# A change to a kernel

A Trainium2 kernel in raw Bass. Each change is traced through the code before it is run; then its result is given, and at the end why.

## The inputs

From the reference program:

~~~python
D_MODEL = 1024
BATCH = 1
SEQ = 1024
DEPTH = 1
GLA_HEADS = 4
GLA_DK = 64
GLA_DV = 128
GLA_KEY_W = GLA_HEADS * GLA_DK
GLA_VAL_W = GLA_HEADS * GLA_DV
GLA_GATE_RANK = 16
GLA_GATE_NORMALIZER = 16.0
GLA_CHUNK = 64
POOL_GROUPS = 4
POOL_WINDOWS = (2, 4, 8, 16)
POOL_W = D_MODEL // 2
POOL_GW = POOL_W // POOL_GROUPS
IN_WIDTHS = (GLA_KEY_W, GLA_KEY_W, GLA_VAL_W, GLA_VAL_W, GLA_GATE_RANK, POOL_W, D_MODEL, D_MODEL)
D_IN = sum(IN_WIDTHS)
N_GROUPS = 4
EXPERTS_PER_GROUP = 8
N_EXPERTS = N_GROUPS * EXPERTS_PER_GROUP
TOP_K_IN_GROUP = 2
D_EXPERT = 256
MOE_BLOCK = 128
NORM_EPS = 1e-6
MIX_WIDTH = D_MODEL
CONV_WIDTH = MIX_WIDTH // 2
ATTN_HEADS = 8
HEAD_DIM = (MIX_WIDTH - CONV_WIDTH) // ATTN_HEADS
ATTN_WIDTH = ATTN_HEADS * HEAD_DIM
CONV_K = 3
DILATED_CONFIGS = ((128, 1), (512, 4), (2048, 16))
Q_BLOCK = 128
NUM_BUCKETS = 32
MAX_DISTANCE = 1024
EPS = 1e-6
NEG = -1e30
_drawn_inputs = setup_inputs
def setup_inputs(seed=0):
    out = dict(first_inputs(seed))
    for name, value in second_inputs(seed + 1).items():
        if name != "x":
            out[name + "_2"] = value
    return out
def setup_inputs(seed=0):
    import zlib
    import numpy as np
    out = dict(_drawn_inputs(seed))
    spreads = {}
    factors = {'b_router_group': 7.763,
     'b_router_expert': 3.416,
     'conv_b_2': 8.0,
     'q_norm_w_2': 8.0,
     'k_norm_w_2': 8.0,
     'rel_bias_2': 3.091}
    for name, (base, spread) in spreads.items():
        noise = np.random.default_rng([zlib.crc32(name.encode()), seed]).standard_normal(out[name].shape)
        drawn = base * np.exp(spread * noise) if base else spread * noise
        out[name] = __import__('jax').numpy.asarray(drawn.astype(out[name].dtype))
    for name, factor in factors.items():
        out[name] = (out[name] * factor).astype(out[name].dtype)
    return out
~~~

## The kernel

This version passes the check below. Parts that the changes do not touch are left out, as marked.

~~~python
import numpy as np
import concourse.bass as bass
from concourse import mybir
F32 = mybir.dt.float32
F32R = mybir.dt.float32r
BF16 = mybir.dt.bfloat16
I32 = mybir.dt.int32
U32 = mybir.dt.uint32
ALU = mybir.AluOpType
ACTF = mybir.ActivationFunctionType
AX_X = mybir.AxisListType.X
P = 128
T = 1024
D = 1024
NT = T // P
KC = D // P
EPS = 1e-6
NEG = -1e30
NE = 32
NOV = 15
ROWS = (NE + NOV) * P
NGA = 384
NGB = 512
KB = 1024
# ... lines 25 to 47 left out
    def bucket(rel):
        n = np.abs(rel)
        nf = np.maximum(n, 1).astype(np.float32)
        large = 8 + (np.log(nf / np.float32(8)) / np.float32(np.log(1024 / 8)) * np.float32(8)).astype(np.int32)
        return np.where(rel > 0, 16, 0) + np.where(n < 8, n, np.minimum(large, 15))
# ... lines 53 to 62 left out
class Sem:
    def __init__(self, nc, name):
        self.s = nc.alloc_semaphore(name)
        self.n = 0
class Build:
    def __init__(self, nc):
        self.nc = nc
        self.pe, self.act, self.dve, self.pool, self.sp = nc.tensor, nc.scalar, nc.vector, nc.gpsimd, nc.sync
        self.engines = [self.pe, self.act, self.dve, self.pool, self.sp]
        self.sem = {k: Sem(nc, "s_" + k) for k in ("pe", "act", "dve", "pool")}
        self.memo = {}
        self.dsem = {}
        self.base = (nc.sbuf_base + 31) // 32 * 32
        self.psum = nc.alloc_psum_tensor("ps", [P, 8, 512], F32)
        self.free = [[] for _ in range(8)]
        self.nbank = 0
        self.kept = set()
    def sb(self, name, shape, dt, off):
        return self.nc.alloc_sbuf_tensor_at(name, shape, dt, offset=self.base + off)
    def wait(self, eng, *toks):
        for t in toks:
            if t is None:
                continue
            if isinstance(t, list):
                self.wait(eng, *t)
                continue
            s, v = t
            key = (id(eng), id(s))
            if self.memo.get(key, 0) < v:
                eng.wait_ge(s.s, v)
                self.memo[key] = v
    def inc(self, ins, s, d=1):
        ins.then_inc(s.s, d)
        s.n += d
        return (s, s.n)
    def P(self, ins):
        return self.inc(ins, self.sem["pe"])
    def A(self, ins):
        return self.inc(ins, self.sem["act"])
    def V(self, ins):
        return self.inc(ins, self.sem["dve"])
    def G(self, ins):
        return self.inc(ins, self.sem["pool"])
    def dma(self, eng, slot, out, in_, **kw):
        if slot not in self.dsem:
            self.dsem[slot] = Sem(self.nc, "d_" + slot)
        return self.inc(eng.dma_start(out, in_, **kw), self.dsem[slot], 16)
    def banks(self, n):
        while self.nbank % 8 + n > 8 or any(self.nbank % 8 + j in self.kept for j in range(n)):
            self.nbank += 1
        b = self.nbank % 8
        self.nbank += n
        for j in range(b, b + n):
            self.wait(self.pe, self.free[j])
            self.free[j] = []
        return b
    def release(self, b, n, *toks):
        for j in range(b, b + n):
            self.free[j] = self.free[j] + list(toks)
    def barrier(self, engines=None):
        toks = [(s, s.n) for s in self.sem.values() if s.n]
        for e in engines or self.engines:
            self.wait(e, toks)
def fa(ap, dims):
    return bass.AP(ap.tensor, ap.offset, [list(ap.ap[0])] + [list(d) for d in dims])
class Stream:
    def __init__(self, b, name, tiles, raw, hi, lo, guard=()):
        self.b, self.tiles, self.name = b, tiles, name
        self.raw = [b.sb(f"{name}_raw{i}", [P, 8, 256], F32, o) for i, o in enumerate(raw)]
        self.hi = [b.sb(f"{name}_hi{i}", [P, 8, 256], F32R, o) for i, o in enumerate(hi)]
        self.lo = [b.sb(f"{name}_lo{i}", [P, 8, 256], F32R, o) for i, o in enumerate(lo)]
        self.guard = list(guard)
        self.loaded, self.split_tok, self.used = {}, {}, {}
        self.nl = self.ns = 0
    def load(self):
        i = self.nl
        if i >= len(self.tiles):
            return
        self.nl += 1
        b, n = self.b, len(self.raw)
        b.wait(b.sp, self.guard if i == 0 else None, self.split_tok.get(i - n))
        toks = []
        for j, (k0, k1, c0, c1, src) in enumerate(self.tiles[i]):
            toks.append(b.dma(b.sp, f"{self.name}{i % n}_{j}", self.raw[i % n][:, k0:k1, c0:c1], src))
        self.loaded[i] = toks
    def split(self):
        i = self.ns
        if i >= len(self.tiles):
            return
        self.ns += 1
        b, n, m = self.b, len(self.raw), len(self.hi)
        kk = max(t[1] for t in self.tiles[i])
        cc = max(t[3] for t in self.tiles[i])
        raw, hi, lo = self.raw[i % n][:, 0:kk, 0:cc], self.hi[i % m][:, 0:kk, 0:cc], self.lo[i % m][:, 0:kk, 0:cc]
        b.wait(b.act, self.loaded[i], self.used.get(i - m))
        ta = b.A(b.act.activation(hi, raw, ACTF.Copy))
        b.wait(b.dve, self.loaded[i], self.used.get(i - m), ta)
        tv = b.V(b.dve.tensor_tensor(lo, raw, hi, ALU.subtract))
        self.split_tok[i] = [ta, tv]
    def ahead(self, i):
        while self.ns < min(i + 2, len(self.tiles)):
            self.split()
            self.load()
    def parts(self, i):
        m = len(self.hi)
        return self.hi[i % m], self.lo[i % m]
def col_tile(w, c0, width=256):
    src = w[:, c0:c0 + width].rearrange("(k p) n -> p k n", p=P)
    return [(0, src.shape[1], 0, width, src)]
def build(nc, a, out, meta):
    at = meta
    b = Build(nc)
    pe, act, dve, pool, sp = b.pe, b.act, b.dve, b.pool, b.sp
    ps = b.psum
    wait = b.wait
# ... lines 178 to 193 left out
    o += 1024
    stat = b.sb("stat", [P, 96], F32, o)
    o += 384
    assert o <= 15 * KB
    def cs(name):
        n, w = at[name]
        return cst[:, n:n + w]
# ... lines 201 to 220 left out
    def dram(name, shape, dt=F32):
        return nc.dram_tensor(name, shape, dt).ap()
# ... lines 223 to 229 left out
    ycd = dram("ycd", [2, 512, T])
    def rstd_chain(ss, n, scale):
        wait(dve, (b.sem["act"], b.sem["act"].n), (b.sem["dve"], b.sem["dve"].n))
        t = b.V(dve.tensor_scalar(ss, ss, scale, EPS, ALU.mult, ALU.add))
        wait(dve, t)
        t = b.V(dve.reciprocal(ss, ss))
        wait(act, t)
        return b.A(act.activation(ss, ss, ACTF.Sqrt))
# ... lines 238 to 265 left out
    for j in range(NOV):
        t_yz = b.dma(pool, "yz", yd[(NE + j) * P:(NE + j + 1) * P, :], zt[:])
    def split_evac(src, hi, lo, *toks):
        wait(act, *toks)
        ta = b.A(act.activation(hi, src, ACTF.Copy))
        wait(dve, *toks, ta)
        tv = b.V(dve.tensor_tensor(lo, src, hi, ALU.subtract))
        return ta, tv
    tsq = []
    for i in range(NT):
        wait(act, t_x[i], tsq[i - 2] if i >= 2 else None)
        s2 = xs[i % 2]
        tsq.append(b.A(act.activation(s2[:], xt[i][:], ACTF.Square, accum_out=stat[:, i:i + 1])))
        if i % 4 == 3:
            t_r = rstd_chain(stat[:, i - 3:i + 1], 4, 1.0 / D)
            wait(dve, t_r, t_g1)
    wait(dve, t_r)
# ... lines 283 to 288 left out
    for i in range(NT):
        wait(dve, tr_free[i % 2])
        t = b.V(dve.scalar_tensor_tensor(xs[i % 2][:], xt[i][:], stat[:, i:i + 1], g1b[:], ALU.mult, ALU.mult))
        bk = b.banks(2)
        wait(pe, t)
# ... lines 294 to 296 left out
        tr_free[i % 2] = t
        src = ps[:, bk:bk + 2, :].rearrange("p b (k t) -> p (b k) t", t=P)
        ta, tv = split_evac(src, hhi[:, :, i * P:(i + 1) * P], hlo[:, :, i * P:(i + 1) * P], t)
        b.release(bk, 2, ta, tv)
    st.split()
    st.load()
    t_h = [ta, tv]
    wait(pe, t_h)
    def mm3_channels(W, c0, H, kk, k0=0, koff=0, halves=(0, 1), bk=None):
        bk = b.banks(2) if bk is None else bk
        (whi, wlo), (xhi, xlo) = W, H
        for k in range(kk):
            for j, (w, x) in enumerate(((whi, xhi), (whi, xlo), (wlo, xhi))):
                for half in halves:
                    last = pe.matmul(ps[:, bk + half, :], w[:, k0 + k, c0:c0 + P],
                                     x[:, koff + k, half * 512:(half + 1) * 512],
                                     start=(k == 0 and j == 0), stop=(k == kk - 1 and j == 2))
        return bk, b.P(last)
    def mm3_tokens(W, lhs):
        bk = b.banks(1)
        for k in range(KC):
            for j, (x, w) in enumerate(((0, 0), (0, 1), (1, 0))):
                last = pe.matmul(ps[:, bk, 0:256], lhs(x, k), W[w][:, k, :],
                                 start=(k == 0 and j == 0), stop=(k == KC - 1 and j == 2))
        return bk, b.P(last)
    wait(pe, t_oh)
    bk = b.banks(2)
# ... lines 324 to 334 left out
    def wait_parts(i):
        wait(pe, st.split_tok[i])
    n = 0
    t_uT, t_q, t_k, t_v, t_rg = [], [], [], [], []
    for tt in range(2):
        st.ahead(n)
        wait_parts(n)
        for m in range(2):
            bk, t = mm3_channels(st.parts(n), m * P, H1, KC)
            wait(act, t)
            t2 = b.A(act.activation(uT[2 * tt + m][:, 16:16 + T], ps[:, bk:bk + 2, :].rearrange("p b t -> p (b t)"), ACTF.Copy))
            b.release(bk, 2, t2)
            t_uT.append(t2)
# ... lines 348 to 351 left out
    bk, t = mm3_channels(st.parts(n), 0, H1, KC)
# ... lines 353 to 358 left out
    b.release(bk, 2, t_al)
    for dst, toks in ((qT, t_q), (kT, t_k)):
        st.ahead(n)
        wait_parts(n)
# ... lines 363 to 370 left out
    for c in range(4):
        st.ahead(n)
        wait_parts(n)
        for i in range(NT):
            bk, t = mm3_tokens(st.parts(n), lambda x, k: H1[x][:, k, i * P:(i + 1) * P])
            src = ps[:, bk, 0:256]
            if c < 2:
                wait(act, t)
                t2 = b.A(act.activation(vt[:, i, c * 256:c * 256 + 256], src, ACTF.Copy))
                b.release(bk, 1, t2)
                t_v.append(t2)
            else:
                cc = (c - 2) * 256
                wait(act, t)
                t2 = b.A(act.activation(rg[:, i, cc:cc + 256], src, ACTF.Silu))
                b.release(bk, 1, t2)
                wait(dve, t2, t_small)
# ... lines 388 to 438 left out
    wait(dve, t, t2)
    t = b.V(dve.tensor_tensor(gf, gf, e_[:], ALU.subtract))
    wait(pe, t)
    bb = b.banks(4)
# ... lines 443 to 448 left out
    wait(act, t_b)
    t_eb = b.A(act.activation(eb[:].rearrange("p h t -> p (h t)"), bps, ACTF.Exp, scale=1.0 / 16))
    blast = ps[:, bb:bb + 4, :].rearrange("p b (c n) -> p (b c) n", n=64)[:, :, 63:64]
    wait(dve, t_b, t_eb)
    t = b.V(dve.tensor_copy(bl[:], blast[:, :, 0]))
    wait(dve, t)
    t = b.V(dve.tensor_tensor(e_[:].rearrange("p (c n) -> p c n", n=64), fa(bl[:], [(1, 32), (0, 64)]),
                              ps[:, bb:bb + 4, :].rearrange("p b (c n) -> p (b c) n", n=64), ALU.subtract))
    wait(act, t)
    t_ee = b.A(act.activation(e_[:], e_[:], ACTF.Exp, scale=1.0 / 16))
    t_en = b.A(act.activation(a_[:], bps, ACTF.Exp, scale=-1.0 / 16))
    b.release(bb, 4, t_en, t)
    kf = kT[:].rearrange("p h t -> p (h t)")
    qf = qT[:].rearrange("p h t -> p (h t)")
    wait(dve, t_ee, t_k)
    t_ke = b.V(dve.tensor_tensor(e_[:], e_[:], kf, ALU.mult))
    wait(dve, t_eb, t_q)
# ... lines 466 to 478 left out
    wait(act, t)
    t_kend = b.A(act.activation(kend[:].rearrange("p i n -> p (i n)"), ps[:, kb:kb + 4, :].rearrange("p b n -> p (b n)"), ACTF.Copy))
    b.release(kb, 4, t_kend)
    wait(pe, t_kend, t_v)
    t_S = {}
    for c4 in range(4):
        ib = b.banks(2)
        cl = range(4 * c4, min(4 * c4 + 4, 15))
        def inc_at(c, hp):
            col = ((c - 4 * c4) // 2) * 256 + hp * P
            return ib + c % 2, col
# ... lines 490 to 499 left out
        for c in cl:
            toks = []
            for hp in range(2):
                bk, col = inc_at(c, hp)
                src = ps[:, bk, col:col + P]
                if c == 0:
                    toks.append(b.V(dve.tensor_copy(Sx[:, hp, 1, :], src)))
                else:
                    wait(dve, t_S[c], t_dec)
                    toks.append(b.V(dve.scalar_tensor_tensor(Sx[:, hp, c + 1, :], Sx[:, hp, c, :], dec[:, hp, c:c + 1], src,
                                                             ALU.mult, ALU.add)))
            t_S[c + 1] = toks
# ... lines 512 to 529 left out
    def gla_out(i, t_st):
        ob = b.banks(2)
        def o_(h, lo=0, hi=P):
            return ps[lo:hi, ob + h % 2, (h // 2) * P:(h // 2 + 1) * P]
# ... lines 534 to 547 left out
        for h in range(4):
            b.A(act.activation(osc[i % 2][:, h * P:(h + 1) * P], o_(h), ACTF.Square,
                               accum_out=stat[:, 16 + 4 * i + h:17 + 4 * i + h]))
        t = rstd_chain(stat[:, 16 + 4 * i:20 + 4 * i], 4, 1.0 / P)
        wait(dve, t, t_rg)
        for h in range(4):
            t = b.V(dve.scalar_tensor_tensor(osc[i % 2][:, h * P:(h + 1) * P], o_(h),
                                             stat[:, 16 + 4 * i + h:17 + 4 * i + h], rg[:, i, h * P:(h + 1) * P], ALU.mult, ALU.mult))
        b.release(ob, 2, t)
        return t
    def gla_turn(i, t):
        tb = b.banks(1)
        wait(pe, t)
        for h in range(4):
            last = pe.transpose(ps[:, tb, h * P:(h + 1) * P], osc[i % 2][:, h * P:(h + 1) * P], ident)
        t = b.P(last)
        os_free[i % 2] = t
        ta, tv = split_evac(ps[:, tb, :].rearrange("p (h t) -> p h t", h=4), ohi[:, :, i * P:(i + 1) * P],
                            olo[:, :, i * P:(i + 1) * P], t)
        b.release(tb, 1, ta, tv)
        t_oT.extend([ta, tv])
    t_st = scores(0)
    prev = None
# ... lines 571 to 588 left out
    for g in range(4):
# ... lines 590 to 599 left out
        wait(dve, dfree[g % 2])
        t = b.V(dve.scalar_tensor_tensor(df[:], cur[:, 16:16 + T], 1.0 / w, uT[g][:, 16:16 + T], ALU.mult, ALU.subtract))
        t = b.V(dve.tensor_tensor(pfix[:], cur[:, 16:32], cst[:, n0:n0 + 16], ALU.mult))
        wait(dve, t)
        t = b.V(dve.tensor_tensor(df[:, 0:16], pfix[:], uT[g][:, 16:32], ALU.subtract))
        wait(dve, t)
        bk = b.banks(2)
# ... lines 607 to 610 left out
        dfree[g % 2] = t
        src = ps[:, bk:bk + 2, :].rearrange("p b t -> p (b t)")
        wait(act, t)
        ta = b.A(act.activation(mhi[:, g, :], src, ACTF.Copy, scale=vecs[:, g:g + 1]))
        wait(dve, t, ta)
        tv = b.V(dve.scalar_tensor_tensor(mlo[:, g, :], src, vecs[:, g:g + 1], mhi[:, g, :], ALU.mult, ALU.subtract))
        b.release(bk, 2, ta, tv)
        t_mix += [ta, tv]
    ghi = b.sb("ghi", [P, KC, T], F32R, 127 * KB)
    glo = b.sb("glo", [P, KC, T], F32R, 159 * KB)
# ... lines 621 to 623 left out
    def sg_load(m):
        for s in range(2):
            wait(sp, sgfree.get(m - 2), t_sg[m + 8 * s])
            t_sgl[m, s] = b.dma(sp, f"sgl{s}{m % 2}", sg[s][m % 2][:], sgd[(m + 8 * s) * P:(m + 8 * s + 1) * P, :])
# ... lines 628 to 634 left out
    for tt in range(4):
# ... lines 636 to 643 left out
        for mm in range(2):
            m = 2 * tt + mm
            by, t1 = mm3_channels(st.parts(n), mm * P, (ohi, olo), 4)
            bp, t2 = mm3_channels(st.parts(n), mm * P, (mhi, mlo), 4, k0=4)
            s1, s2 = sg[0][m % 2], sg[1][m % 2]
            wait(dve, t1, t_sgl[m, 0])
            ta = b.V(dve.tensor_tensor(s1[:], s1[:], ps[:, by:by + 2, :].rearrange("p b t -> p (b t)"), ALU.mult))
            b.release(by, 2, ta)
            wait(dve, t2, t_sgl[m, 1])
            tb_ = b.V(dve.tensor_tensor(s2[:], s2[:], ps[:, bp:bp + 2, :].rearrange("p b t -> p (b t)"), ALU.mult))
            b.release(bp, 2, tb_)
            wait(dve, ta, tb_)
            t = b.V(dve.tensor_tensor(s1[:], s1[:], s2[:], ALU.add))
            ta, tv = split_evac(s1[:], ghi[:, m, :], glo[:, m, :], t)
            sgfree[m] = [ta, tv]
            t_g += [ta, tv]
            if m + 2 < 8:
                sg_load(m + 2)
# ... lines 662 to 664 left out
    wo.used.update({-3: t_P2, -2: t_P2, -1: t_P2})
    x1 = b.sb("x1", [P, NT, D], F32, 15 * KB)
    h2 = [b.sb(f"h2{i}", [P, D], F32, 79 * KB + i * 4 * KB) for i in range(2)]
    h2T = [b.sb(f"h2T{i}", [P, KC, P], F32, 87 * KB + i * 4 * KB) for i in range(2)]
# ... lines 669 to 676 left out
    wait(sp, t_P2)
    t_xr = [b.dma(sp, f"xr{i}", x1[:, i, :], a["x"][i * P:(i + 1) * P, :]) for i in range(NT)]
    wo.split()
    wo.load()
# ... lines 681 to 690 left out
    def out_proj(i, tt):
        wait(pe, wo.split_tok[tt])
        bk, t = mm3_tokens(wo.parts(tt), lambda x, k: (ghi, glo)[x][:, k, i * P:(i + 1) * P])
        wait(dve, t, t_xr[i])
        dst = x1[:, i, tt * 256:tt * 256 + 256]
        t_x1[i, tt] = b.V(dve.tensor_tensor(dst, dst, ps[:, bk, 0:256], ALU.add))
        b.release(bk, 1, t_x1[i, tt])
        return t
# ... lines 699 to 703 left out
    def h2_norm(i):
        wait(act, [t_x1[i, tt] for tt in range(4)], t_wo, h2free[i % 2])
        b.A(act.activation(h2[i % 2][:], x1[:, i, :], ACTF.Square, accum_out=stat[:, 48 + i:49 + i]))
        t = rstd_chain(stat[:, 48 + i:49 + i], 1, 1.0 / D)
        wait(dve, t, t_wr)
        t_h2[i] = b.V(dve.scalar_tensor_tensor(h2[i % 2][:], x1[:, i, :], stat[:, 48 + i:49 + i], g2b[:], ALU.mult, ALU.mult))
        wait(pool, t_h2[i])
        t_h2d.append(b.dma(pool, f"h2d{i % 2}", h2d[i * P:(i + 1) * P, :], h2[i % 2][:]))
    def h2_turn(i):
        bk = b.banks(2)
        wait(pe, t_h2[i])
        for k in range(KC):
            last = pe.transpose(ps[:, bk + k // 4, (k % 4) * P:(k % 4 + 1) * P], h2[i % 2][:, k * P:(k + 1) * P], ident)
        t = b.P(last)
        h2free[i % 2] = [t, t_h2d[i]]
        wait(act, t, hTfree[i % 2])
        ta = b.A(act.activation(h2T[i % 2][:], ps[:, bk:bk + 2, :].rearrange("p b (k t) -> p (b k) t", t=P), ACTF.Copy))
        b.release(bk, 2, ta)
        return ta
    def h2_logits(i, ta):
        wait(pe, ta, t_wr)
        for k in range(KC):
            last = pe.matmul(lg[:, i, 0:36], h2T[i % 2][:, k, :], wr[:, k, :], start=(k == 0), stop=(k == KC - 1))
        hTfree[i % 2] = b.P(last)
    ro = 193 * KB
    def rt(name, shape, dt=F32):
        nonlocal ro
        nb = 4
        for s in shape[1:]:
            nb *= s
        x = b.sb(name, shape, dt, ro)
        ro += (nb + 31) // 32 * 32
        assert ro <= 201 * KB or 47 * KB <= ro <= 79 * KB, ro
        return x
    L = rt("L", [P, NT, 36])
# ... lines 739 to 768 left out
    def V(ins):
        t = b.V(ins)
        wait(dve, t)
        return t
# ... lines 773 to 775 left out
    def route(i):
# ... lines 777 to 779 left out
        V(dve.max(M8[:, i, :], G8[:, i, :]))
        t = b.V(dve.tensor_tensor(gx[:, i, :], L[:, i, 0:4], fa(M8[:, i, 0:1], [(0, 4)]), ALU.subtract))
        V(dve.max_index(X8[:, i, :], M8[:, i, :], G8[:, i, :]))
        wait(act, t)
        t_ex.append(b.A(act.activation(gx[:, i, :], gx[:, i, :], ACTF.Exp, accum_out=gp[:, i:i + 1])))
        V(dve.tensor_copy(gi[:, i:i + 1], X8[:, i, 0:1]))
        V(dve.tensor_scalar(ohg[:, i, :], cs("iota")[:, 0:4], gi[:, i:i + 1], None, ALU.is_equal))
# ... lines 787 to 789 left out
        V(dve.max(m8[:, i, :], es[:, i, :]))
        t = b.V(dve.tensor_tensor(w12[:, 1, i:i + 1], m8[:, i, 1:2], m8[:, i, 0:1], ALU.subtract))
        V(dve.max_index(x8[:, i, :], m8[:, i, :], es[:, i, :]))
        wait(act, t)
# ... lines 794 to 827 left out
    def w_view(kind, w):
        if kind == "d":
            return w.rearrange("(p j) (q n) -> p (j q) n", j=2, n=256)
        return w.rearrange("(p k) n -> p k n", p=P)
# ... lines 832 to 866 left out
    incl = sc[cur][:, 32:64]
    V(dve.tensor_tensor(obs[:], incl, ov[:, 32:64], ALU.subtract))
    V(dve.tensor_scalar(obs[:], obs[:], 128.0, float(NE * P - P), ALU.mult, ALU.add))
    V(dve.tensor_tensor(obs[:], obs[:], cs("base"), ALU.subtract))
    wait(dve, tr)
    tm = [V0(dve.tensor_tensor(tmp[j], O12[j][:], fa(obs[:], [(0, NT), (1, 32)]), ALU.mult)) for j in range(2)]
# ... lines 873 to 915 left out
    xg = [b.sb(f"xg{i}", [P, D], F32, 47 * KB + i * 4 * KB) for i in range(3)]
    xT = [[b.sb(f"xT{x}{i}", [P, KC, P], F32R, 59 * KB + (2 * i + x) * 4 * KB) for x in range(2)] for i in range(2)]
    ya = [b.sb(f"ya{i}", [P, D], F32, 75 * KB + i * 4 * KB) for i in range(2)]
    sgm = [b.sb(f"sgm{i}", [P, 256], F32, 83 * KB + i * KB) for i in range(2)]
    aT = [[b.sb(f"aT{x}{i}", [P, 2, P], F32R, 85 * KB + (2 * i + x) * KB) for x in range(2)] for i in range(2)]
    for e in (act, dve, pool, sp):
        wait(e, t_row, t_lg, t_ov)
    t_f = {k: None for k in ("xg0", "xg1", "xg2", "xT0", "xT1", "ya0", "ya1", "sgm0", "sgm1", "aT0", "aT1",
                             "bx", "bg0", "bg1", "ba", "bd")}
    t_xg, t_xT, t_up2, t_act, t_aT = {}, {}, {}, {}, {}
    TERMS = ((0, 0), (0, 1), (1, 0))
    def e_gather(nb, row):
        s = nb % 3
        wait(pool, t_f[f"xg{s}"], t_row, t_h2d)
        ins = pool.indirect_dma_start(xg[s][:], None, h2d, bass.IndirectOffsetOnAxis(rowi[:, row:row + 1], 0))
        key = f"{b.tag}xg{s}"
        if key not in b.dsem:
            b.dsem[key] = Sem(nc, "d_" + key)
        t_xg[nb] = b.inc(ins, b.dsem[key], 16)
    def e_turn(nb):
        s, q = nb % 3, nb % 2
        wait(pe, t_xg[nb], t_f["bx"])
        v = xg[s][:].rearrange("p (d k) -> p k d", k=KC)
        for k in range(KC):
            last = pe.transpose(ps[:, k // 4, (k % 4) * P:(k % 4 + 1) * P], v[:, k, :], ident)
        t = b.P(last)
        t_f[f"xg{s}"] = t
        wait(act, t_f[f"xT{q}"])
        src = ps[:, 0:2, :].rearrange("p b (k t) -> p (b k) t", t=P)
        t_xT[nb] = t_f["bx"] = list(split_evac(src, xT[q][0][:], xT[q][1][:], t))
    def e_up(nb, parts, toks, done):
        q = nb % 2
        wait(pe, t_xT[nb], t_f[f"bg{q}"])
        for s in range(2):
            wait(pe, toks[s])
            for k in range(KC):
                for j, (x, w) in enumerate(TERMS):
                    last = pe.matmul(ps[:, 2 + q, s * 256:s * 256 + 256], xT[q][x][:, k, :], parts[s][w][:, k, :],
                                     start=(k == 0 and j == 0), stop=(k == KC - 1 and j == 2))
            t = b.P(last)
            done(s, t)
        t_f[f"xT{q}"] = t_up2[nb] = t
    def e_gate(nb):
        q = nb % 2
        wait(act, t_up2[nb], t_f[f"sgm{q}"])
        ta = b.A(act.activation(sgm[q][:], ps[:, 2 + q, 0:256], ACTF.Silu))
        wait(dve, ta)
        t_act[nb] = t_f[f"bg{q}"] = b.V(dve.tensor_tensor(sgm[q][:], sgm[q][:], ps[:, 2 + q, 256:512], ALU.mult))
    def e_act(nb):
        q = nb % 2
        wait(pe, t_act[nb], t_f["ba"])
        v = sgm[q][:].rearrange("p (f j) -> p j f", j=2)
        for j in range(2):
            last = pe.transpose(ps[:, 4, j * P:(j + 1) * P], v[:, j, :], ident)
        t = b.P(last)
        t_f[f"sgm{q}"] = t
        wait(act, t_f[f"aT{q}"])
        t_aT[nb] = t_f["ba"] = list(split_evac(ps[:, 4, 0:256].rearrange("p (j t) -> p j t", j=2), aT[q][0][:], aT[q][1][:], t))
    def e_down(nb, parts, tok, row0):
        q = nb % 2
        wait(pe, t_aT[nb], t_f["bd"], tok)
        wv = [x[:].rearrange("p (j h q) n -> p j h (q n)", j=2, h=2) for x in parts]
        for half in range(2):
            for f in range(2):
                for j, (x, w) in enumerate(TERMS):
                    last = pe.matmul(ps[:, 5 + half, :], aT[q][x][:, f, :], wv[w][:, f, half, :],
                                     start=(f == 0 and j == 0), stop=(f == 1 and j == 2))
        t = b.P(last)
        t_f[f"aT{q}"] = t
        wait(act, t, t_f[f"ya{q}"])
        wait(dve, t, t_f[f"ya{q}"])
        ta = b.A(act.activation(ya[q][:, 0:512], ps[:, 5, :], ACTF.Copy))
        tv = b.V(dve.tensor_copy(ya[q][:, 512:1024], ps[:, 6, :]))
        t_f["bd"] = [ta, tv]
        wait(pool, ta, tv)
        t_f[f"ya{q}"] = b.dma(pool, f"{b.tag}ya{q}", yd[row0:row0 + P, :], ya[q][:])
        return t
    def main_up(e):
        ids = [wat["g", e], wat["u", e]]
        def done(s, t):
            ew.used[ids[s]] = t
        e_up(e, [ew.parts(i) for i in ids], [ew.split_tok[i] for i in ids], done)
    def main_down(e):
        i = wat["d", e]
        ew.used[i] = e_down(e, ew.parts(i), ew.split_tok[i], e * P)
    b.tag = ""
    for e in range(3):
        e_gather(e, e)
    e_turn(0)
    e_turn(1)
    main_up(0)
    e_gate(0)
    for e in range(NE + 1):
        if e + 1 < NE:
            main_up(e + 1)
        for _ in range(3):
            if ew.ns < len(worder) and ew.ns - 5 <= (wat["g", e + 1] if e + 1 < NE else len(worder)):
                ew.split()
                ew.load()
        if e + 1 < NE:
            e_gate(e + 1)
        if e < NE:
            e_act(e)
        if e + 2 < NE:
            e_turn(e + 2)
        if e >= 1:
            main_down(e - 1)
        if e + 3 < NE:
            e_gather(e + 3, e + 3)
    t_y = [t_f["ya0"], t_f["ya1"]]
    w2 = a["w_in_2"]
    tl2 = []
    for c in range(4):
        for o1, o2 in ((0, 1024), (512, 1536)):
            tl2.append([(0, 8, 0, 128, w2[:, o1 + c * P:o1 + (c + 1) * P].rearrange("(k p) n -> p k n", p=P)),
                        (0, 8, 128, 256, w2[:, o2 + c * P:o2 + (c + 1) * P].rearrange("(k p) n -> p k n", p=P))])
    tl2 += [col_tile(w2, 2048 + 256 * i) for i in range(8)]
    st = Stream(b, "wB", tl2, [193 * KB, 169 * KB], [143 * KB, 159 * KB], [151 * KB, 185 * KB])
    nw = len(worder)
    st.split_tok[-2] = [ew.split_tok[i] for i in range(nw - 4, nw)]
    st.used[-2] = [ew.used[i] for i in range(nw - 5, nw)]
    st.load()
    st.split()
    gfb = b.sb("gfb", [P, D], F32, 201 * KB)
    t_gf = b.dma(sp, "gfb", gfb[:], a["norm_f_g"].partition_broadcast(P))
    b.barrier()
    for e in b.engines:
        wait(e, t_y, t_ov)
    nov = nc.values_load(ovi[0:1, 16:17], min_val=0, max_val=NOV)
    main_sem, main_memo = b.sem, dict(b.memo)
    b.sem = {k: Sem(nc, "o_" + k) for k in main_sem}
    b.tag = "o"
    for j in range(NOV):
        with nc.If(nov > j):
            for k in t_f:
                t_f[k] = None
            ereg = nc.values_load(ovi[0:1, j:j + 1], engines=(sp.engine,), min_val=0, max_val=NE - 1)
            t_ow = []
            for s, kind in enumerate("gud"):
                w = wsrc[kind][bass.ds(ereg, 1), :, :].rearrange("o d n -> (o d) n")
                if s == 2:
                    wait(sp, t_ow[0])
                t = b.dma(sp, f"ow{s}", ew.raw[s % 2][:], w_view(kind, w))
                q = (0, 1, 4)[s]
                t_ow.append(list(split_evac(ew.raw[s % 2][:], ew.hi[q][:], ew.lo[q][:], t)))
            parts = [(ew.hi[q], ew.lo[q]) for q in (0, 1, 4)]
            e_gather(0, NE + j)
            e_turn(0)
            e_up(0, parts, t_ow, lambda s, t: None)
            e_gate(0)
            e_act(0)
            e_down(0, parts[2], t_ow[2], (NE + j) * P)
            b.barrier()
            for e in b.engines:
                wait(e, t_f["ya0"])
        nc.end_all_ifs()
    b.sem, b.memo, b.tag = main_sem, main_memo, ""
    yg = [[b.sb(f"yg{j}{i}", [P, D], F32, 47 * KB + (2 * j + i) * 4 * KB) for i in range(2)] for j in range(2)]
    gnb = b.sb("gnb", [P, D], F32, 63 * KB)
    hs = [b.sb(f"hs{i}", [P, D], F32, 71 * KB + i * 4 * KB) for i in range(2)]
    ug = [b.sb(f"ug{i}", [P, D], F32, 177 * KB + i * 4 * KB) for i in range(2)]
    khi = b.sb("khi", [P, KC, T], F32R, 79 * KB)
    klo = b.sb("klo", [P, KC, T], F32R, 111 * KB)
    t_yg, yfree, t_x2, t_u, t_s, t_hs, t_k = {}, {}, {}, {}, {}, {}, {}
    t_x3, hsfree = [], [None, None]
    def y_gather(i):
        for j in range(2):
            wait(pool, yfree.get(i - 2), t_dst)
            ins = pool.indirect_dma_start(yg[j][i % 2][:], None, yd, bass.IndirectOffsetOnAxis(dsti[:, i, j:j + 1], 0))
            key = f"yg{j}{i % 2}"
            if key not in b.dsem:
                b.dsem[key] = Sem(nc, "d_" + key)
            t_yg[i, j] = b.inc(ins, b.dsem[key], 16)
    def combine(i):
        q = i % 2
        for j in range(2):
            wait(dve, t_yg[i, j], t_wgt)
            t = b.V(dve.scalar_tensor_tensor(x1[:, i, :], yg[j][q][:], wgt[:, i, j:j + 1], x1[:, i, :], ALU.mult, ALU.add))
            wait(dve, t)
        yfree[i] = t_x2[i] = t
        wait(act, t, hsfree[q])
        b.A(act.activation(hs[q][:], x1[:, i, :], ACTF.Square, scale=1.0 / 32, accum_out=stat[:, 64 + 2 * i:65 + 2 * i]))
        wait(pool, t, t_gf, t_s.get(i - 2))
        t_u[i] = b.G(pool.tensor_tensor(ug[q][:], x1[:, i, :], gfb[:], ALU.mult))
        if i + 2 < NT:
            y_gather(i + 2)
    def norms(i):
        q = i % 2
        s1, s2 = stat[:, 64 + 2 * i:65 + 2 * i], stat[:, 65 + 2 * i:66 + 2 * i]
        wait(act, t_u[i], (b.sem["act"], b.sem["act"].n))
        t = b.A(act.activation(hs[q][:], ug[q][:], ACTF.Square, scale=1.0 / 32, accum_out=s2))
        wait(dve, t)
        V(dve.tensor_scalar(s1, s1, EPS, None, ALU.add))
        V(dve.reciprocal(s1, s1))
        V(dve.tensor_scalar(s2, s2, s1, EPS, ALU.mult, ALU.add))
        t = b.V(dve.reciprocal(s2, s2))
        wait(act, t)
        t = b.A(act.activation(stat[:, 64 + 2 * i:66 + 2 * i], stat[:, 64 + 2 * i:66 + 2 * i], ACTF.Sqrt))
        wait(act, t)
        t_s[i] = b.A(act.activation(x1[:, i, :], ug[q][:], ACTF.Copy, scale=s1))
        wait(sp, t_s[i])
        t_x3.append(b.dma(sp, f"x3{i}", x3d[i * P:(i + 1) * P, :], x1[:, i, :]))
    def last_norm(i):
        q = i % 2
        wait(dve, t_s[i], t_gn)
        t_hs[i] = b.V(dve.scalar_tensor_tensor(hs[q][:], x1[:, i, :], stat[:, 65 + 2 * i:66 + 2 * i], gnb[:], ALU.mult, ALU.mult))
        bk = b.banks(2)
        wait(pe, t_hs[i])
        for k in range(KC):
            last = pe.transpose(ps[:, bk + k // 4, (k % 4) * P:(k % 4 + 1) * P], hs[q][:, k * P:(k + 1) * P], ident)
        t = b.P(last)
        hsfree[q] = t
        src = ps[:, bk:bk + 2, :].rearrange("p b (k t) -> p (b k) t", t=P)
        t_k[i] = list(split_evac(src, khi[:, :, i * P:(i + 1) * P], klo[:, :, i * P:(i + 1) * P], t))
        b.release(bk, 2, *t_k[i])
    y_gather(0)
    y_gather(1)
    t_gn = b.dma(sp, "gnb", gnb[:], a["norm_w_2"].partition_broadcast(P))
    st.load()
    H2 = (khi, klo)
    first, group = {}, {}
    def half_group(j, h):
        tile, c0 = j // 2, (j % 2) * P
        if h == 0:
            first[j] = b.banks(2)
            b.kept |= {first[j], first[j] + 1}
        wait(pe, st.split_tok[tile], [t_k[i] for i in range(4 * h, 4 * h + 4)])
        group[j] = mm3_channels(st.parts(tile), c0, H2, KC, halves=(h,), bk=first[j])
    for i in range(NT + 2):
        if i < NT:
            combine(i)
        if 0 <= i - 1 < NT:
            norms(i - 1)
        if i >= 2:
            last_norm(i - 2)
            if i - 2 == 4:
                st.split()
                st.load()
            if 3 <= i - 2 <= 5:
                half_group(i - 5, 0)
    for j in range(3):
        half_group(j, 1)
    b.kept = set()
    qc = b.sb("qc", [P, 4, T], F32, 15 * KB)
    kc = b.sb("kc", [P, 4, T + 128], F32, 31 * KB)
    ub = b.sb("ub", [P, T], F32, 49 * KB)
    cu = b.sb("cu", [P, T + 8], F32, 53 * KB)
    cz = b.sb("cz", [P, T], F32, 53 * KB + 4128)
    sz = b.sb("sz", [P, T], F32, 53 * KB + 4128 + 4 * KB)
    yh = b.sb("yh", [P, T], F32R, 53 * KB + 4128 + 8 * KB)
    yl = b.sb("yl", [P, T], F32R, 53 * KB + 4128 + 12 * KB)
    vs = [b.sb(f"vs{i}", [P, 256], F32, 74 * KB + i * KB) for i in range(4)]
    b.barrier((act, dve, pool))
    V(dve.memset(cu[:, 0:4], 0.0))
    V(dve.memset(cu[:, 4 + T:8 + T], 0.0))
    V(dve.tensor_scalar(vecs[:, 22:23], vecs[:, 20:21], 0.125, None, ALU.mult))
    n = 0
    t_yc = None
    def conv_group(n, m):
        j = 2 * n + m
        if j in group:
            return group[j]
        return mm3_channels(st.parts(n), m * P, H2, KC)
    for c in range(4):
        st.ahead(n)
        wait_parts(n)
        bu, t1 = conv_group(n, 0)
        wait(act, t1)
        t_u = b.A(act.activation(ub[:], ps[:, bu:bu + 2, :].rearrange("p b t -> p (b t)"), ACTF.Copy))
        b.release(bu, 2, t_u)
        bc, t2 = conv_group(n, 1)
        st.used[n] = t2
        n += 1
        wait(dve, t2, t_u)
        t = V(dve.tensor_tensor(cu[:, 4:4 + T], ub[:], ps[:, bc:bc + 2, :].rearrange("p b t -> p (b t)"), ALU.mult))
        b.release(bc, 2, t)
        V(dve.tensor_scalar(cz[:], cu[:, 3:3 + T], vecs[:, 4 + c:5 + c], vecs[:, 16 + c:17 + c], ALU.mult, ALU.add))
        for k in (1, 2):
            V(dve.scalar_tensor_tensor(cz[:], cu[:, 3 + k:3 + k + T], vecs[:, 4 + 4 * k + c:5 + 4 * k + c], cz[:], ALU.mult, ALU.add))
        st.ahead(n)
        wait_parts(n)
        bg, t1 = conv_group(n, 0)
        wait(dve, t1)
        t = V(dve.tensor_tensor(cz[:], cz[:], ps[:, bg:bg + 2, :].rearrange("p b t -> p (b t)"), ALU.mult))
        b.release(bg, 2, t)
        bz, t2 = conv_group(n, 1)
        st.used[n] = t2
        n += 1
        wait(act, t2, (b.sem["dve"], b.sem["dve"].n))
        t = b.A(act.activation(sz[:], ps[:, bz:bz + 2, :].rearrange("p b t -> p (b t)"), ACTF.Silu))
        b.release(bz, 2, t)
        wait(dve, t, t_yc)
        t = V(dve.tensor_tensor(cz[:], cz[:], sz[:], ALU.mult))
        wait(act, t_yc)
        ta, tv = split_evac(cz[:], yh[:], yl[:], t)
        wait(pool, ta, tv)
        t_yc = [b.dma(pool, "ych", ycd[0, c * P:(c + 1) * P, :], yh[:].bitcast(F32)), b.dma(pool, "ycl", ycd[1, c * P:(c + 1) * P, :], yl[:].bitcast(F32))]
        wait(dve, tv, ta)
    wait(dve, t_x3)
    wait(act, t_x3)
    V(dve.memset(kc[:, :, 0:64], 0.0))
    t_kz = V(dve.memset(kc[:, :, 64 + T:], 0.0))
    sq, rs = ub, cz
    for which in range(2):
        for tt in range(2):
            st.ahead(n)
            wait_parts(n)
            for mm in range(2):
                m = 2 * tt + mm
                bq, t = mm3_channels(st.parts(n), mm * P, H2, KC)
                src = ps[:, bq:bq + 2, :].rearrange("p b t -> p (b t)")
                wait(act, t, (b.sem["dve"], b.sem["dve"].n), (b.sem["pe"], b.sem["pe"].n))
                ta = b.A(act.activation(sq[:], src, ACTF.Square))
                bs = b.banks(2)
                wait(pe, ta)
                for half in range(2):
                    last = pe.matmul(ps[:, bs + half, :], cs("blk"), sq[:, half * 512:half * 512 + 512], start=True, stop=True)
                t2 = b.P(last)
                wait(dve, t2)
                t = V(dve.tensor_scalar(rs[:], ps[:, bs:bs + 2, :].rearrange("p b t -> p (b t)"), EPS, None, ALU.add))
                b.release(bs, 2, t)
                t = V(dve.reciprocal(rs[:], rs[:]))
                wait(act, t)
                t = b.A(act.activation(rs[:], rs[:], ACTF.Sqrt))
                wait(dve, t)
                if which == 0:
                    t = V(dve.scalar_tensor_tensor(rs[:], src, vecs[:, 22:23], rs[:], ALU.mult, ALU.mult))
                    tq = b.V(dve.tensor_copy(qc[:, m, :].rearrange("p (b r j) -> p b r j", r=4, j=32),
                                             rs[:].rearrange("p (b j r) -> p b r j", r=4, j=32)))
                    wait(dve, tq)
                else:
                    t = V(dve.scalar_tensor_tensor(kc[:, m, 64:64 + T], src, vecs[:, 21:22], rs[:], ALU.mult, ALU.mult))
                b.release(bq, 2, t)
            st.used[n] = (b.sem["pe"], b.sem["pe"].n)
            n += 1
    t_qk = t
    t_vd, vfree = [], [None] * 4
    for c in range(4):
        st.ahead(n)
        wait_parts(n)
        for i in range(NT):
            r, kcnk = i // 2, i % 2
            if c < 2:
                s0 = 512 * kcnk + r
                bk, t = mm3_tokens(st.parts(n), lambda x, k: H2[x][:, k, s0:s0 + 509:4])
                fn, dd = ACTF.Copy, vd
                dst = dd.rearrange("(u q r) n -> u r q n", q=P, r=4)[kcnk, r, :, (c % 2) * 256:(c % 2) * 256 + 256]
            else:
                bk, t = mm3_tokens(st.parts(n), lambda x, k: H2[x][:, k, i * P:(i + 1) * P])
                fn, dd = ACTF.Silu, zd
                dst = zd[i * P:(i + 1) * P, (c % 2) * 256:(c % 2) * 256 + 256]
            q = i % 4
            wait(act, t, vfree[q])
            ta = b.A(act.activation(vs[q][:], ps[:, bk, 0:256], fn))
            b.release(bk, 1, ta)
            wait(pool, ta)
            vfree[q] = b.dma(pool, f"vs{q}", dst, vs[q][:])
            t_vd.append(vfree[q])
        st.used[n] = t
        n += 1
    t_P6 = t
    tb_ = b.sb("tbias", [P, 8, 1248], F32, 79 * KB)
    va = b.sb("va", [P, 9, 512], F32, 118 * KB)
    vc = b.sb("vc", [P, 8, 512], F32, 191 * KB)
    zr = [b.sb(f"zr{i}", [P, 512], F32, 136 * KB + i * 2 * KB) for i in range(2)]
    Sb = [b.sb(f"Sb{i}", [P, 512], F32, 49 * KB + i * 2 * KB) for i in range(4)]
    PT = [b.sb(f"PT{i}", [P, 512], F32, 57 * KB + i * 2 * KB) for i in range(4)]
    yt = [b.sb(f"yt{i}", [P, 512], F32, 65 * KB + i * 2 * KB) for i in range(2)]
    nm = b.sb("nm", [P, 64], F32, 69 * KB)
    dn = b.sb("dn", [P, 64], F32, 69 * KB + 256)
    rd = b.sb("rd", [P, 64], F32, 69 * KB + 512)
    ath = b.sb("ath", [P, 4, T], F32R, 143 * KB)
    atl = b.sb("atl", [P, 4, T], F32R, 159 * KB)
    for e in (act, dve, pool, sp):
        wait(e, t_P6)
    b.barrier((act, dve, pool, sp))
    wait(sp, t_gad, t_vd)
    stA = b.sb("stA", [P, 8, 256], F32, 143 * KB)
    stB = b.sb("stB", [P, 8, 480], F32, 151 * KB)
    t_tb = []
    for h in range(8):
        t_tb.append(b.dma(sp, f"tb{h}", stA[:, h, :], bass.AP(gad.tensor, h * (NGA + NGB) + 1, [[1, 4], [4, 32], [1, 256]])))
        t_tb.append(b.dma(sp, f"tc{h}", stB[:, h, :], bass.AP(gad.tensor, h * (NGA + NGB) + NGA + 1, [[0, 4], [1, 32], [1, 480]])))
    t_vc = b.dma(sp, "vc", vc[:].rearrange("p (r u) n -> p r u n", r=4), vd.rearrange("(u q r) n -> q r u n", q=P, r=4))
    t_vz = [b.V(dve.memset(va[0:64, 0, :], 0.0)), b.V(dve.memset(va[64:128, 8, :], 0.0))]
    t_va = [b.dma(sp, "va0", va[64:128, 0, :], vd[0:64, :]), b.dma(sp, "va1", va[0:64, 8, :], vd[T - 64:T, :]),
            b.dma(sp, "va2", va[:, 1:8, :], vd[64:T - 64, :].rearrange("(c p) n -> p c n", p=P))] + t_vz
    wait(dve, t_tb)
    back_a = fa(stA[:, :, 255:256], [(256, 8), (-1, 256)])
    V(dve.tensor_copy(tb_[:, :, 768:1248], fa(stB[:, :, 479:480], [(480, 8), (-1, 480)])))
    for o in range(0, 768, 256):
        V(dve.tensor_copy(tb_[:, :, o:o + 256], back_a))
    V(dve.memset(tb_[:, :, 0:64], NEG))
    V(dve.memset(tb_[:, :, 704:768], NEG))
    sfr, tfr, ofr, xfr = [None] * 3, [None] * 2, [None] * 2, [None]
    Sfree, PTfree = [None] * 4, [None] * 4
    t_zr, zfree, ytfree = {}, {}, {}
    units = [(blk, h) for blk in range(8) for h in range(8)]
    t_E, t_PT = {}, {}
    wait(pe, t_qk, t_kz)
    b.barrier((pe,))
    def z_load(blk):
        wait(sp, zfree.get(blk - 2))
        t_zr[blk] = b.dma(sp, f"zr{blk % 2}", zr[blk % 2][:],
                            bass.AP(zd.tensor, blk * P * 512, [[512, 4], [2048, 32], [1, 512]]))
    def a_scores(u):
# ... lines 1322 to 1334 left out
        wait(dve, t, Sfree[sl])
        tv = b.V(dve.tensor_tensor_reduce(Sb[sl][:].rearrange("p (a x) -> p a x", a=2),
                                          ps[:, s, :].rearrange("p (a x) -> p a x", a=2),
                                          fa(tb_[:, h, off:off + 256], [(stride, 2), (1, 256)]), -1.0, 3.0e38, ALU.add, ALU.min,
                                          nm[:, u:u + 1]))
        sfr[s] = tv
        wait(act, tv)
        t_E[u] = b.A(act.activation(Sb[sl][:], Sb[sl][:], ACTF.Exp, bias=nm[:, u:u + 1], scale=-1.0, accum_out=dn[:, u:u + 1]))
    def a_turn(u):
        s, sl = u % 2, u % 4
# ... lines 1345 to 1349 left out
        if u % 2:
            wait(act, t, PTfree[sl])
            t_PT[u] = b.A(act.activation(PT[sl][:], ps[:, 3 + s, :], ACTF.Copy))
        else:
            wait(dve, t, PTfree[sl])
            t_PT[u] = b.V(dve.tensor_copy(PT[sl][:], ps[:, 3 + s, :]))
        tfr[s] = t_PT[u]
    def a_out(u):
# ... lines 1358 to 1377 left out
        y = yt[blk % 2]
        wait(dve, t, (b.sem["act"], b.sem["act"].n), t_zr[blk], ytfree.get(blk - 2))
        V(dve.reciprocal(rd[:, blk * 8:blk * 8 + 8], dn[:, blk * 8:blk * 8 + 8]))
        t = V(dve.tensor_tensor(y[:].rearrange("p (h d) -> p h d", h=8), ps[:, ob, :].rearrange("p (h d) -> p h d", h=8),
# ... lines 1382 to 1391 left out
        ytfree[blk] = t
        src = ps[:, 7, :].rearrange("p (c r j) -> p c r j", c=4, r=4)
        hi = ath[:, :, blk * P:(blk + 1) * P].rearrange("p c (j r) -> p c r j", r=4)
        lo = atl[:, :, blk * P:(blk + 1) * P].rearrange("p c (j r) -> p c r j", r=4)
        wait(act, t)
        for c in range(4):
            ta = b.A(act.activation(hi[:, c], src[:, c], ACTF.Copy))
        wait(dve, ta)
        for c in range(4):
            tv = b.V(dve.tensor_tensor(lo[:, c], src[:, c], hi[:, c].bitcast(F32), ALU.subtract))
        toks = [ta, tv]
        xfr[0] = toks
        t_at.extend(toks)
# ... lines 1405 to 1409 left out
    NU = len(units)
# ... lines 1411 to 1437 left out
            def lhs(x, k):
                s = slice(i * P, (i + 1) * P)
                return yc[:, x, k, s] if k < 4 else (ath, atl)[x][:, k - 4, s]
# ... lines 1441 to 1450 left out
_W = ["norm1_g", "w_in", "w_alpha_up", "b_alpha", "gla_norm_g", "w_gla_branch", "pool_w", "pool_scale", "w_pool_branch", "w_out",
      "norm2_g", "w_exp_gate", "w_exp_up", "w_exp_down"]
_V = ["norm_f_g"]
_S = ["norm_w_2", "w_in_2", "conv_w_2", "conv_b_2", "q_norm_w_2", "k_norm_w_2", "rel_bias_2", "w_out_2"]
# ... lines 1455 to 1468 left out
def program(nc, at, arr):
    a = {}
    for k, v in arr.items():
        a[k] = nc.dram_tensor("in_" + k, v.shape, mybir.dt.from_np(v.dtype), kind="ExternalInput").ap()
    out = nc.dram_tensor("out_0", [T, D], F32, kind="ExternalOutput").ap()
    build(nc, a, out, at)
def kernel(**inputs):
    import concourse.bacc as bacc
    from concourse.bass_utils import run_bass_kernel_spmd as run
    at, arr = arrays_of({k: np.asarray(v) for k, v in inputs.items()})
    nc = bacc.Bacc("TRN2", target_bir_lowering=False, num_devices=1)
    program(nc, at, arr)
    r = run(nc, [{"in_" + k: v for k, v in arr.items()}], core_ids=[0])
    return r.results[0]["out_0"].reshape(1, T, D)
~~~

## The check

Each version is built for the chip and then run in the instruction-level simulator with its race detector on. The run must end, and the outputs must be finite and agree with the reference within bounds. A version can fail by a data race, a semaphore race, a deadlock, NaN or inf, wrong values, a read of memory that it has not written, or a refusal by the build. The simulator fills memory that was never written with NaN and refuses most reads of bytes that still belong to an earlier tile.

## Change 1, to the kernel above

~~~diff
--- before.py
+++ after.py
@@ -1073,10 +1073,12 @@
     yg = [[b.sb(f"yg{j}{i}", [P, D], F32, 47 * KB + (2 * j + i) * 4 * KB) for i in range(2)] for j in range(2)]
     gnb = b.sb("gnb", [P, D], F32, 63 * KB)
     hs = [b.sb(f"hs{i}", [P, D], F32, 71 * KB + i * 4 * KB) for i in range(2)]
+    junk = b.sb("junk", [P, D], F32, 67 * KB)
     ug = [b.sb(f"ug{i}", [P, D], F32, 177 * KB + i * 4 * KB) for i in range(2)]
     khi = b.sb("khi", [P, KC, T], F32R, 79 * KB)
     klo = b.sb("klo", [P, KC, T], F32R, 111 * KB)
     t_yg, yfree, t_x2, t_u, t_s, t_hs, t_k = {}, {}, {}, {}, {}, {}, {}
+    t_q2, t_tr, t_hi = {}, {}, {}
     t_x3, hsfree = [], [None, None]
     def y_gather(i):
         for j in range(2):
@@ -1093,18 +1095,19 @@
             t = b.V(dve.scalar_tensor_tensor(x1[:, i, :], yg[j][q][:], wgt[:, i, j:j + 1], x1[:, i, :], ALU.mult, ALU.add))
             wait(dve, t)
         yfree[i] = t_x2[i] = t
-        wait(act, t, hsfree[q])
-        b.A(act.activation(hs[q][:], x1[:, i, :], ACTF.Square, scale=1.0 / 32, accum_out=stat[:, 64 + 2 * i:65 + 2 * i]))
+        wait(act, t, (b.sem["act"], b.sem["act"].n))
+        b.A(act.activation(junk[:], x1[:, i, :], ACTF.Square, scale=1.0 / 32, accum_out=stat[:, 64 + 2 * i:65 + 2 * i]))
         wait(pool, t, t_gf, t_s.get(i - 2))
         t_u[i] = b.G(pool.tensor_tensor(ug[q][:], x1[:, i, :], gfb[:], ALU.mult))
         if i + 2 < NT:
             y_gather(i + 2)
+    def square2(i):
+        wait(act, t_u[i], (b.sem["act"], b.sem["act"].n))
+        t_q2[i] = b.A(act.activation(junk[:], ug[i % 2][:], ACTF.Square, scale=1.0 / 32, accum_out=stat[:, 65 + 2 * i:66 + 2 * i]))
     def norms(i):
         q = i % 2
         s1, s2 = stat[:, 64 + 2 * i:65 + 2 * i], stat[:, 65 + 2 * i:66 + 2 * i]
-        wait(act, t_u[i], (b.sem["act"], b.sem["act"].n))
-        t = b.A(act.activation(hs[q][:], ug[q][:], ACTF.Square, scale=1.0 / 32, accum_out=s2))
-        wait(dve, t)
+        wait(dve, t_q2[i])
         V(dve.tensor_scalar(s1, s1, EPS, None, ALU.add))
         V(dve.reciprocal(s1, s1))
         V(dve.tensor_scalar(s2, s2, s1, EPS, ALU.mult, ALU.add))
@@ -1117,7 +1120,7 @@
         t_x3.append(b.dma(sp, f"x3{i}", x3d[i * P:(i + 1) * P, :], x1[:, i, :]))
     def last_norm(i):
         q = i % 2
-        wait(dve, t_s[i], t_gn)
+        wait(dve, t_s[i], t_gn, hsfree[q])
         t_hs[i] = b.V(dve.scalar_tensor_tensor(hs[q][:], x1[:, i, :], stat[:, 65 + 2 * i:66 + 2 * i], gnb[:], ALU.mult, ALU.mult))
         bk = b.banks(2)
         wait(pe, t_hs[i])
@@ -1125,8 +1128,16 @@
             last = pe.transpose(ps[:, bk + k // 4, (k % 4) * P:(k % 4 + 1) * P], hs[q][:, k * P:(k + 1) * P], ident)
         t = b.P(last)
         hsfree[q] = t
+        t_tr[i] = (bk, t)
+        wait(act, t)
         src = ps[:, bk:bk + 2, :].rearrange("p b (k t) -> p (b k) t", t=P)
-        t_k[i] = list(split_evac(src, khi[:, :, i * P:(i + 1) * P], klo[:, :, i * P:(i + 1) * P], t))
+        t_hi[i] = b.A(act.activation(khi[:, :, i * P:(i + 1) * P], src, ACTF.Copy))
+    def last_lo(i):
+        bk, t = t_tr[i]
+        wait(dve, t, t_hi[i])
+        src = ps[:, bk:bk + 2, :].rearrange("p b (k t) -> p (b k) t", t=P)
+        tv = b.V(dve.tensor_tensor(klo[:, :, i * P:(i + 1) * P], src, khi[:, :, i * P:(i + 1) * P], ALU.subtract))
+        t_k[i] = [t_hi[i], tv]
         b.release(bk, 2, *t_k[i])
     y_gather(0)
     y_gather(1)
@@ -1141,18 +1152,21 @@
             b.kept |= {first[j], first[j] + 1}
         wait(pe, st.split_tok[tile], [t_k[i] for i in range(4 * h, 4 * h + 4)])
         group[j] = mm3_channels(st.parts(tile), c0, H2, KC, halves=(h,), bk=first[j])
-    for i in range(NT + 2):
+    for i in range(NT + 3):
         if i < NT:
             combine(i)
+        if 0 <= i - 2 < NT:
+            last_norm(i - 2)
         if 0 <= i - 1 < NT:
+            square2(i - 1)
             norms(i - 1)
-        if i >= 2:
-            last_norm(i - 2)
-            if i - 2 == 4:
+        if 0 <= i - 3 < NT:
+            last_lo(i - 3)
+            if i - 3 == 4:
                 st.split()
                 st.load()
-            if 3 <= i - 2 <= 5:
-                half_group(i - 5, 0)
+            if 3 <= i - 3 <= 5:
+                half_group(i - 6, 0)
     for j in range(3):
         half_group(j, 1)
     b.kept = set()
~~~

### Trace

1. The hunks in order.
 - Buffers: adds `junk` `[P, D]` F32 at 67 KB and the dictionaries `t_q2, t_tr, t_hi`.
 - `combine`: the first Square now writes `junk`, not `hs[q]`. Its wait becomes `t` plus the current act count, and `hsfree[q]` goes.
 - `square2(i)`: the second Square moves here from `norms`, with `junk` as destination and `stat` column 65+2i as accumulator.
 - `norms`: waits on `t_q2[i]`.
 - `last_norm`: the dve wait gains `hsfree[q]`. The hi half stays, while the lo half and `b.release` move to `last_lo(i)`.
 - The loop runs `NT + 3` = 11 trips in the order combine(i), last_norm(i-2), square2(i-1), norms(i-1), last_lo(i-3). The split moves to i-3 == 4, and `half_group(i - 6, 0)` runs for i = 6, 7, 8.

2. Does `junk` overlap anything live? It takes 67 to 71 KB. `yg` ends at 63 KB, `gnb` takes 63 to 67, `hs` takes 71 to 79, and `khi` starts at 79. The earlier owner of these bytes is `xT` (59 to 75 KB), written by act and dve and read by pe. `b.barrier()` after the main expert loop makes act wait for all those counts, and each overflow block ends with its own barrier. Nothing persistent such as `wgt` can lie there, since `xT` covers the range throughout the experts. Later `yh` and `yl` reuse the bytes after `b.barrier((act, dve, pool))`. The placement holds.

3. Are the writes into `junk` ordered with each other? Both Squares run on act, and each first waits for `(b.sem["act"], b.sem["act"].n)`, which covers the previous Square's completion. `junk` is only written, never read. Its operands are SBUF F32 on ScalarE, as before.

4. Are the statistics ready for `norms`? For i = 0, combine(0) in trip 0 writes column 64, then square2(0) in trip 1 waits for the full act count and writes column 65. `wait(dve, t_q2[i])` therefore covers both. The pool product into `ug[q]` waits for `t_s.get(i - 2)`. For i = 2 that is `t_s[0]`, recorded in trip 1 before combine(2), and it follows square2(0) through the dve chain. This closes.

5. Does `hs[q]` keep its guard? It is now written only by dve in `last_norm` and read by the pe transposes. For i = 2, `hsfree[0]` is tile 0's transpose token, and the dve wait includes it. The removed act wait protected a write that no longer exists.

6. Is the weight tile for the half groups split in time? `half_group(2, 0)` runs in trip 8 and uses tile 1. The split of tile 1 is issued in trip 7, when i-3 == 4. Groups 0 and 1 use tile 0, split before the loop. Their `t_k[0..3]` are recorded by last_lo(3) in trip 6, just before `half_group(0, 0)`. No key is missing.

7. Now the PSUM banks. `banks(2)` waits only for tokens already recorded in `self.free`, then sets the list to `[]`. Apart from the banks in `kept`, it has no notion of a bank whose release is still to come. Tile j's pair is taken in trip j+2 and released in trip j+3, after tile j+1's `banks(2)`. Question: can tile j+1 receive tile j's pair?

8. Take the counter entering the loop at s modulo 8, with s = 0 first.
 - Trips 2 to 6: tiles 0 to 4 take (0,1), (2,3), (4,5), (6,7), (0,1). Tile 4 takes (0,1) after last_lo(0) in trip 3 released them. Trip 6 then runs last_lo(3), and group 0 takes (2,3), released by last_lo(1); kept = {2,3}.
 - Trip 7: tile 5 takes (4,5), released by last_lo(2). last_lo(4) releases (0,1). Group 1 takes (6,7), released by last_lo(3); kept = {2,3,6,7}.
 - Trip 8: tile 6 takes (0,1), waiting for tile 4's tokens. last_lo(5) releases (4,5). Group 2 finds 2 and 3 kept and takes (4,5); kept = {2,...,7}.
 - Trip 9: tile 7 finds 6 and 7 kept, wraps, and takes (0,1).

9. Tile 6 also holds (0,1), and last_lo(6) runs later in trip 9, after last_norm(7). When tile 7 asks, `self.free[0]` and `self.free[1]` are the empty lists left by tile 6's own allocation, so pe waits for nothing about tile 6's readers.

10. Does the left-out starting count matter? With s = 1 the tiles take (1,2), (3,4), (5,6), (0,1), (2,3). Group 0 takes (4,5), tile 5 (6,7), group 1 (0,1), tile 6 (2,3), group 2 (6,7) and tile 7 (2,3). The collision recurs. With s = 3, tiles 6 and 7 both get (4,5). The general reason is that three kept groups hold six banks, so both tiles must share the remaining pair.

11. Could another wait order tile 6's lo read before tile 7's transposes? The pe waits before them are the empty bank lists and `wait(pe, t_hs[7])`. `t_hs[7]` is a dve instruction waiting on `t_s[7]`, `t_gn` and `hsfree[1]`. `t_s[7]` comes from act in norms(7), trip 8, issued after `t_hi[6]`. The hi read is thus upstream: the second Square of tile 7 waits for the full act count, and `t_s[7]` depends on it.

12. The lo read is not upstream. On the dve queue, `t_hs[7]` precedes last_lo(6)'s `tensor_tensor(klo[...], src, khi[...])`. That read waits for `t_tr[6]` and `t_hi[6]`, both older. Once `t_hs[7]` completes, pe may write banks (0,1) while dve reads the same two banks; neither side waits for the other. The Trainium skill's PSUM page says a TensorE write and a VectorE read of one bank and quadrant at once collide, with no arbitration. Both accesses span all 128 partitions, so they meet in every quadrant. Even without an exact overlap in time, the WAR pair is unordered.

13. Does the old order explain the difference? There `split_evac` and `b.release` ran inside `last_norm(6)`, so tile 7's `banks(2)` waited on tile 6's `ta, tv`. The moved release removes exactly that wait.

14. Remaining places: last_lo(7) in trip 10 reads its own pair with both tokens waited. `half_group(j, 1)` needs `t_k[4..7]`, all recorded by then. No wait cycle appears, since every new wait names an earlier instruction.

15. Weighing. The unordered PE write against the DVE read in tile 6's pair is present for every starting count tried. Wrong `klo` values for tile 6 could follow from it, but the race is the first fault met. Nothing printed points to a build refusal or a read of unwritten bytes. The forecast is a data race on PSUM between tile 7's transposes and tile 6's delayed lo subtraction.

Verdict before the run: it fails with a data race (chance of passing: 4 in 100).

### Result

The version failed with a data race.

~~~text
PsumBankConflict: PSUM bank conflict (core 0): PE WRITE(ps) and the earlier DVE READ(ps) both use PSUM bank 0, partitions 0-31, and nothing orders them: the earlier instruction is DVE instruction #827 and engine PE is only synchronized with DVE instructions through #826.
Prior Instruction I-12962 : DVE TensorTensor wait:S[s_pe]>=336 out=[dt.float32r@klo_12472_set+768:[[8192, 128], [1024, 8], [1, 128]]] in=[dt.float32@ps_set:[[4096, 128], [1, 1024]], dt.float32r@khi_12471_set+768:[[8192, 128], [1024, 8], [1, 128]]] op=AluOpType.subtract  update:S[s_dve]++1
Current Instruction I-12951 :  PE Matmult wait:S[s_dve]>=826 out=[dt.float32@ps_set:[[4096, 128], [1, 128]]] in=[dt.float32@cst_49_set:[[872, 128], [1, 128]], dt.float32@hs1_12467_set:[[1024, 128], [1, 128]]] start_tensor_calc=True stop_tensor_calc=True is_transpose=True tile_size=(128, 128) tile_position=(0, 0) 
~~~

## Trying a fix

Steps 9 and 12 found this. DVE #827 is tile 6's `klo` subtraction (offset 768), reading `ps`; I-12951 is tile 7's transpose of `hs1` into bank 0, waiting only for `s_dve` 826, `t_hs[7]`. A repair must release tile 6's pair before tile 7's `banks(2)`.

~~~diff
--- before.py
+++ after.py
@@ -1156,4 +1156,6 @@
         if i < NT:
             combine(i)
+        if 0 <= i - 3 < NT:
+            last_lo(i - 3)
         if 0 <= i - 2 < NT:
             last_norm(i - 2)
@@ -1162,5 +1164,4 @@
             norms(i - 1)
         if 0 <= i - 3 < NT:
-            last_lo(i - 3)
             if i - 3 == 4:
                 st.split()
~~~

Tile 7's `banks(2)` now finds the tokens of `last_lo(6)` and makes pe wait for both reads. The lo half still runs one trip after its hi half. Its `t_hi` comes from the previous trip, so no wait cycle arises. Bank numbers stay the same, and group 2 still takes tile 5's released pair while tile 6 holds its own. The junk buffer and statistics keep their guards. A hidden second fault is the remaining, small risk. Chance of passing: 94 in 100.

The patched version passed the check.

The pass, in the simulator and not on a chip, confirms the cure: tile 7's `banks(2)` finds tile 6's tokens. The early release is one repair and not the only one, as "must" had it: anything that puts both reads of tile 6's pair before the next writes to it, or gives tile 7 another free pair, would do. The lo half still sits one trip behind the hi half, after `combine(i)`. Given up is its place behind `last_norm(i - 2)`, `square2(i - 1)` and `norms(i - 1)`, so it now precedes that trip's `hs` multiply on dve. Half groups taken while a tile is unreleased land on other pairs, so no other place needs mending.

## Why change 1 failed

The deciding rule comes from the code of `banks`: it waits only for tokens already recorded in `self.free[j]` and then empties the list, so a release issued after the next allocation of the same bank does not hold back the writes of that allocation. Before the change, `split_evac` and `b.release` ran inside `last_norm`, ahead of the next tile's `banks(2)`.

A chip can be harmed: by the Trainium skill's PSUM page such a meeting raises `PSUM_COLLISION`. Whether the two accesses overlap in time there is not run.

The trace in hindsight. The forecast was right. Steps 7 to 9 decided it, by counting that tile 7 gets (0,1) while `last_lo(6)` is still to come; step 12 named the pair that the message prints. The result narrows the starting count left open in step 10: bank 0 for tile 6 agrees with the s = 0 walk, and s = 7 skips bank 7 and gives the same walk. Recounting s = 1 and s = 3 gives the pairs stated, (2,3) and (4,5). The general reason in step 10 is incomplete: tile 6 takes its pair while only four banks are kept, and the sharing follows because the rotation then gives group 2 the other free pair. The patched version leaves the walk of bank numbers as it was and moves each tile's lo read and release ahead of the next tile's `banks(2)`, and it passed. The possible wrong `klo` values of step 15 are not shown by any run.

To carry over. When a change delays the release of a rotating PSUM bank past later allocations, walk the allocator with every kept bank included, and check that no bank is handed out again before the tokens of all its readers have been recorded, unless another wait orders those readers before the new write.
